# A change to a kernel

A Trainium2 kernel in raw Bass for eight cores. Each change is traced through the code before it is run; then its result is given, and at the end why.

## The inputs

From the reference program:

~~~python
D_MODEL = 1024
BATCH = 8
SEQ = 2048
DEPTH = 2
DEC_BATCH = 128
DEC_SEQ = 4
PAST_LEN = 16384
D_PLE = 256
EPS = 1e-6
A_GROUPS = 4
D_A = D_MODEL // 2
A_CH = D_A // A_GROUPS
CHUNK = 128
D_B = D_MODEL // 2
CONV_W = 3
C_GROUPS = 4
D_C = D_MODEL // 2
C_CH = D_C // C_GROUPS
POOL_WINDOWS = (2, 4, 8, 16)
MAX_WIN = 16
N_BRANCH = 3
SPLITS = (D_A, 2 * D_A, 2 * D_A + D_B, 2 * D_A + 2 * D_B, 2 * D_A + 3 * D_B, 2 * D_A + 3 * D_B + D_C)
D_IN_TOTAL = 2 * D_A + 3 * D_B + D_C + N_BRANCH * D_MODEL
D_FF = 2816
def setup_inputs(seed: int = 0) -> dict:
    key = jax.random.key(seed)
    ks = iter(jax.random.split(key, 48))
    def nrm(shape, scale):
        return jax.random.normal(next(ks), shape, jnp.float32) * scale
    def gain(shape):
        return 1.0 + nrm(shape, 0.05)
    L = DEPTH
    return {
        'x_prompt': nrm((BATCH, SEQ, D_MODEL), 1.0),
        'x_sample': nrm((DEC_BATCH, DEC_SEQ, D_MODEL), 1.0),
        'state_conv': nrm((L, DEC_BATCH, CONV_W - 1, D_B), 1.0),
        'state_pool': nrm((L, DEC_BATCH, MAX_WIN - 1, D_C), 1.0),
        'p_prompt': nrm((L, BATCH, SEQ, D_PLE), 1.0),
        'p_sample': nrm((L, DEC_BATCH, DEC_SEQ, D_PLE), 1.0),
        'g_ffn1': gain((L, D_MODEL)),
        'w_ffn1_up': nrm((L, D_MODEL, 2 * D_FF), D_MODEL ** -0.5),
        'w_ffn1_down': nrm((L, D_FF, D_MODEL), D_FF ** -0.5),
        'g_mix': gain((L, D_MODEL)),
        'w_in': nrm((L, D_MODEL, D_IN_TOTAL), D_MODEL ** -0.5),
        'a_ln_g': gain((L, D_A)),
        'a_ln_b': nrm((L, D_A), 0.02),
        'a_ws': nrm((L, A_GROUPS, CHUNK, CHUNK), 0.5 * CHUNK ** -0.5),
        'a_bs': 1.0 + nrm((L, A_GROUPS, CHUNK), 0.1),
        'a_out': nrm((L, D_A, D_MODEL), D_A ** -0.5),
        'b_conv': nrm((L, CONV_W, D_B), CONV_W ** -0.5),
        'b_out': nrm((L, D_B, D_MODEL), D_B ** -0.5),
        'c_w': nrm((L, C_GROUPS, C_CH, C_CH), C_CH ** -0.5),
        'c_scale': 1.0 + nrm((L, D_C), 0.1),
        'c_out': nrm((L, D_C, D_MODEL), D_C ** -0.5),
        'w_o': nrm((L, D_MODEL, D_MODEL), D_MODEL ** -0.5),
        'g_ffn2': gain((L, D_MODEL)),
        'w_ffn2_up': nrm((L, D_MODEL, 2 * D_FF), D_MODEL ** -0.5),
        'w_ffn2_down': nrm((L, D_FF, D_MODEL), D_FF ** -0.5),
        'g_ple': gain((L, D_MODEL)),
        'w_ple_gate': nrm((L, D_MODEL, D_MODEL), D_MODEL ** -0.5),
        'w_ple_proj': nrm((L, D_PLE, D_MODEL), D_PLE ** -0.5),
        'g_final': gain((D_MODEL,)),
    }
~~~

## The kernel

This version passes the check below. Parts that the changes do not touch are left out, as marked.

~~~python
import numpy as np
from contextlib import ExitStack
import concourse.bass as bass
import concourse.mybir as mybir
from concourse.bass_utils import run_bass_kernel_spmd
F32 = mybir.dt.float32
BF16 = mybir.dt.bfloat16
AF = mybir.ActivationFunctionType
ALU = mybir.AluOpType
L = 2
D = 1024
DFF = 2816
NF = DFF // 128
DIN = 6144
EPS = 1e-6
NUNIT = 20
UNIT = 1024
NTA = 3
NV = 56
TT = 1088
HEAD = 4
TAIL = 3
LAGS = {"down": (0, 1), "wo": (0, 2), "ple": (1, 2)}
APPLIES = {"down": 8, "wo": 2, "ple": 2, "up": 4, "u": 8, "xc": 8}
G_FFN1, G_MIX, G_FFN2, G_PLE, C_SCALE, B_CONV, LN_G, LN_B = 0, 8, 16, 24, 32, 36, 48, 52
MERGED = [4, 5, 6, 7, 16, 17, 18, 19]
BRANCHES = (1, 2, 0)
BRANCH_ROW = (0, 8, 12)
RSTDX_ENDS = [(4, 8), (3, 6, 9)]
GROUPS = [[(0, 512), (512, 512)], [(0, 384), (384, 384), (768, 320)]]
PARTS = [[[("p", 0, 512)]] * 2, [[("p", 0, 384)]] * 2 + [[("p", 0, 256), ("s", 256, 64)]]]
BLOCKS = [[[0, 1, 2, 3], [4, 5, 6, 7]], [[0, 1, 2], [3, 4, 5], [6, 7, 8]]]
NBLK = [8, 9]
def group_of(t, i):
    return next(g for g, b in enumerate(BLOCKS[t]) if i in b)
def block(i):
    return i * 128, (64 if i == 8 else 128)
class Tally:
    def __init__(self):
        self.sems, self.value, self.after, self.make = {}, {}, {}, None
    def restart(self):
        self.value = {}
    def sem(self, name):
        if name not in self.sems:
            self.sems[name] = self.make(name)
        return self.sems[name]
    def tick(self, name, *key, by=1):
        self.value[name] = self.value.get(name, 0) + by
        self.after[name, key] = self.value[name]
        return self.sem(name), by
    def land(self, name, *key):
        return self.tick(name, *key, by=16)
    def done(self, name, *key):
        return self.sem(name), self.after.get((name, key), 1)
class Ring:
    def __init__(self):
        self.turn, self.held, self.at = 0, {}, {}
    def take(self, among, key, freed_by):
        i = among[self.turn % len(among)]
        self.turn += 1
        self.at[key] = (i, self.held.get(i))
        self.held[i] = freed_by
class CountingWalk:
    def matmul(self, *a, **k):
        return self
# ... lines 66 to 68 left out
    def __init__(self, e):
        self.e, self.seen = e, {}
    def wait_ge(self, sem, n):
        if self.seen.get(sem.num, 0) < n:
            self.seen[sem.num] = n
            self.e.wait_ge(sem, n)
def build_nc():
    nc = bass.Bass("TRN2", target_bir_lowering=False)
    def din(name, shape):
        return nc.dram_tensor(name, list(shape), F32, kind="ExternalInput").ap()
    def dout(name, shape):
        return nc.dram_tensor(name, list(shape), F32, kind="ExternalOutput").ap()
# ... lines 81 to 98 left out
    T = Tally()
    tick, land, done = T.tick, T.land, T.done
    banks_ring, ringA, ringB, ringX, ringR = Ring(), Ring(), Ring(), Ring(), Ring()
# ... lines 102 to 104 left out
        def ffn(w):
            for f in range(NF):
                slabs["up", t, l, w, f] = [(w_up[w][l, :, o + f * 128:o + (f + 1) * 128], 8, 128) for o in (0, DFF)]
            for d in range(8):
                slabs["down", t, l, w, d] = [(w_dn[w][l, a * 128:b * 128, d * 128:(d + 1) * 128], b - a, 128)
                                             for a, b in ((0, 8), (8, 16), (16, NF))]
        def by_chunk(name, src, o, n):
            for j in range(n):
                slabs[name, t, l, j] = [(src[l, :, o + j * 128:o + (j + 1) * 128], 8, 128)]
# ... lines 114 to 141 left out
    def send():
        while len(sent) < len(parts):
            n = len(sent)
            if n >= NUNIT and parts[n - NUNIT][0] not in last_use:
                return
            sent.append(parts[n])
            steps.append(("load", parts[n], last_use[parts[n - NUNIT][0]] if n >= NUNIT else None))
    def free_slab(key, event):
        last_use[key] = event
        send()
    def schedule():
        squares, sums, applies, jobs = [], [], [], []
        age = [0]
        def add(*step):
            steps.append(step)
        def item(*step):
            steps.append(step)
            age[0] += 1
            while squares and squares[0][0] <= age[0]:
                add("sq", *squares.pop(0)[1])
            while sums and sums[0][0] <= age[0]:
                stat()
            for _ in range(min(len(applies), APPLIES.get(step[0], 0))):
                add("apply", *applies.pop(0))
            if jobs:
                for job in jobs.pop(0):
                    run_job(*job)
        def stat():
            t, n, d, g = sums.pop(0)[1]
            while any(entry[1] == (t, n, d, g) for entry in squares):
                add("sq", *squares.pop(0)[1])
            add("stat", t, n, d, g)
            if d == 7 and n == 8:
                add("rstdf", t, g)
            elif d == 7:
                scale(t, n, g)
        def scale(t, n, g):
            ringR.take(range(2), (t, n, g), ("apply", t, n, g, 7))
            add("rstd", t, n, g)
            for c in range(8):
                applies.append((t, n, g, c))
        def need(t, n, g):
            while any(entry[1][:2] == (t, n) and entry[1][3] == g for entry in sums):
                stat()
            while (t, n, g, 7) in applies:
                add("apply", *applies.pop(0))
        def after_x(kind, t, n, d, g):
            sq_lag, sum_lag = LAGS[kind]
            sums.append((age[0] + sum_lag, (t, n, d, g)))
            if sq_lag:
                squares.append((age[0] + sq_lag, (t, n, d, g)))
            else:
                add("sq", t, n, d, g)
        def bank(key, freed_by):
            banks_ring.take(free_banks, key, freed_by)
        def run_job(what, *k):
            if what == "xsq":
                ringX.take(range(3), ("xsq",) + k, ("xsq",) + k)
                add("xsq", *k)
            elif what == "h":
                ringX.take(range(3), ("hb",) + k, ("htr",) + k)
                bank(("htr",) + k, ("hev",) + k)
                add("h", *k)
            elif what == "x":
                bank(("xtr",) + k + (0,), ("xcpa",) + k)
                bank(("xtr",) + k + (1,), ("xcpd",) + k)
                add("x", *k)
            elif what == "y":
                t, i = k
                si = stage_turn[0] % 2
                stage_turn[0] += 1
                bank(("ytr", t, i, 0), ("ycp", t, i, 0))
                bank(("ytr", t, i, 1), ("ycp", t, i, 1))
                add("ystore", t, i, si, stage_hold[si])
                stage_hold[si] = (f"yout{si}", t, i)
            elif what == "biases":
                add("setup_mask")
                bank(("wsum", 0), ("biasmat", 0))
                bank(("wsum", 1), ("biasmat", 1))
                bank(("bdsum",), ("biassmat",))
                add("biases")
            else:
                add(what, *k)
        free_banks[:] = range(6)
        add("setup")
        for i in range(4):
            add("xload", 0, i)
        add("gain_rows", 0)
        send()
        for i in range(4, 8):
            add("xload", 0, i)
        add("setup_loads")
        for i in range(4):
            run_job("xsq", 0, i)
        run_job("rstdx", 0, 0, 4)
        for i in range(4):
            run_job("h", 0, i)
        jobs += [[("xsq", 0, 4), ("xsq", 0, 5)], [("xsq", 0, 6), ("xsq", 0, 7), ("rstdx", 0, 4, 8)],
                 [("h", 0, 4), ("h", 0, 5)], [("h", 0, 6), ("h", 0, 7)], [("x", 0, 0)], [("x", 0, 1)], [("biases",)]]
        jobs += [[("x", 0, i)] for i in range(2, 8)]
        for t in range(2):
            G = GROUPS[t]
            ng = len(G)
            grp = range(ng)
            def ffn(l, w, t=t, ng=ng, grp=grp):
                n = 4 * l + 2 * w
                def up(f, g):
                    k = (t, l, w, f, g)
                    bank(("up_g",) + k, ("silu",) + k)
                    bank(("up_u",) + k, ("act",) + k)
                    ringA.take(range(NTA), ("silu",) + k, ("act",) + k)
                    need(t, n, g)
                    item("up", *k)
# ... lines 255 to 272 left out
                p_left = list(range(NBLK[t])) if w == 0 else []
                def down(d, g):
                    k = (t, l, w, d, g)
                    bank(("down",) + k, ("res",) + k)
                    item("down", *k)
                    after_x("down", t, n + 1, d, g)
                    if p_left:
                        i = p_left.pop(0)
                        bank(("ptr", t, l, i), ("pcopy", t, l, i))
                        add("pload", t, l, i)
# ... lines 283 to 291 left out
            def mixer(l, t=t, ng=ng, grp=grp):
                pcs_due = []
                def pc():
                    k = pcs_due.pop(0)
                    bank(("pc",) + k, ("pcs",) + k)
                    add("pc", *k)
# ... lines 298 to 324 left out
                def sgate():
                    k = sg_due.pop(0)
                    bank(("sg",) + k, ("sgb",) + k)
                    ringB.take(range(2), ("sgb",) + k, ("sgmul",) + k)
                    add("sgate", *k)
# ... lines 330 to 373 left out
                for g in grp:
                    for d in range(8):
# ... lines 376 to 378 left out
                        if g == ng - 1:
                            free_slab(("wo", t, l, d), ("wo", t, l, d, g))
            def ple(l, t=t, ng=ng, grp=grp):
                for g in grp:
                    need(t, 4 * l + 3, g)
# ... lines 384 to 395 left out
            for l in range(L):
                ffn(l, 0)
                mixer(l)
                ffn(l, 1)
                if l == L - 1:
                    assert not jobs
                    if t == 0:
                        add("gain_rows", 1)
                        for i in range(9):
                            add("xload", 1, i)
                        jobs += [[], [], [], [], [], [], [("xsq", 1, 0)], [("xsq", 1, 1)],
                                 [("xsq", 1, 2)], [("rstdx", 1, 0, 3)], [("h", 1, 0)], [("h", 1, 1)], [("h", 1, 2)],
                                 [("xsq", 1, 3)], [("xsq", 1, 4)], [("xsq", 1, 5)],
                                 [("rstdx", 1, 3, 6)], [("h", 1, 3), ("h", 1, 4)], [("h", 1, 5), ("xsq", 1, 6)], [("xsq", 1, 7)],
                                 [("xsq", 1, 8)], [("rstdx", 1, 6, 9)], [("h", 1, 6), ("h", 1, 7)], [("h", 1, 8)],
                                 [("y", 0, 0)], [("y", 0, 1)], [("x", 1, 0)], [("y", 0, 2)]]
                        for i in range(1, 6):
                            jobs += [[("x", 1, i)], [("y", 0, i + 2)]]
                        jobs += [[("x", 1, i)] for i in range(6, 9)]
                    else:
                        jobs += [[]] * 10 + [[("y", 1, i)] for i in range(3)] + [[]] * 5 + [[("y", 1, i)] for i in range(3, 6)]
                ple(l)
            if t == 0:
                bank_at["stat_bank"] = (5, banks_ring.held[5])
                free_banks[:] = range(5)
# ... lines 421 to 426 left out
    with ExitStack() as es:
        def sb(name, shape, dt=F32):
            return es.enter_context(nc.sbuf_tensor("sb_" + name, list(shape), dt))
        xT = sb("xT", [128, 8, TT])
        hT = sb("hT", [128, 8, TT], BF16)
        R = sb("R", [128, 22, TT], BF16)
        pT = sb("pT", [128, 2, TT], BF16)
        units = [sb(f"unit{i}", [128, UNIT], BF16) for i in range(NUNIT)]
        stage = [sb(f"stage{i}", [128, D]) for i in range(2)]
# ... lines 436 to 450 left out
        scr = sb("scr", [128, 1]); epsb = sb("epsb", [128, 1])
# ... lines 452 to 457 left out
        gfin = sb("gfin", [128, D])
# ... lines 459 to 461 left out
        banks = [es.enter_context(nc.psum_tensor(f"bank{i}", [128, 512], F32)) for i in range(8)]
        T.make = lambda name: es.enter_context(nc.semaphore("s_" + name))
# ... lines 464 to 468 left out
        gain_rows = levs[:, :, :].rearrange("p a t -> p (a t)")[:, 0:D]
        lng, lnb = stage[0][0:64, 0:512], stage[0][0:64, 512:1024]
        banks_bf = [b[:, :].bitcast(BF16) for b in banks]
        def slab_views(key):
            return [units[unit_of[key, q]][:, 0:kc * c].rearrange("p (k c) -> p k c", c=c) for q, (_, kc, c) in enumerate(slabs[key])]
        def part_in(key, q):
            return done(f"unit{unit_of[key, q]}", key, q)
        def v_block(i):
            return R[:64, 20, 0:512] if i == 8 else v_rows[:, i * 512:(i + 1) * 512]
        def vcol(l, off, c):
            o = l * NV + off + c
            return vec_sb[:, o:o + 1]
        def gain_col(n, c):
            return vcol(n // 4, (G_FFN1, G_MIX, G_FFN2, G_PLE)[n % 4], c)
        def cols(t, g):
            c0, n = GROUPS[t][g]
            return c0, n, slice(c0, c0 + n)
        def stat_bank(g):
            return banks[7 - g]
        def x_rows(i):
            return R[:, 4 + 2 * i:6 + 2 * i, :].rearrange("p a t -> p (a t)").bitcast(F32)[:block(i)[1], 0:D]
        def square(t, g, d):
            c0, n = GROUPS[t][g]
            if t:
                return R[:, d, c0:c0 + n]
            if g == 0:
                return R[:, d // 2, (d % 2) * 512:(d % 2) * 512 + 512]
            rows = (cinp[:, :] if d < 4 else xcs[:, :, :].rearrange("p a t -> p (a t)")).bitcast(BF16)
            return rows[:, (d % 4) * 512:(d % 4) * 512 + 512]
        def h_rows(key):
            return xcb[xcb_at[key][0]][:, :].bitcast(BF16)[:block(key[2])[1], 0:D]
        def xsrc(t, i):
            return (xs, 64) if i == 8 else (xp[t * 1024 + i * 128:t * 1024 + (i + 1) * 128, :], 128)
        def tensor_program(e):
            w = Waits(e)
            def take(*key):
                b, freed = bank_at[key]
                if freed:
                    w.wait_ge(*done(*freed))
                return banks[b]
            def chain(out, pairs, each=None):
                last = None
                for i, (lt, rh) in enumerate(pairs):
                    if each:
                        w.wait_ge(*done(*each(i)))
                    last = e.matmul(out, lt, rh, start=(i == 0), stop=(i == len(pairs) - 1))
                return last
            def weights(*key):
                for q in range(len(slabs[key])):
                    w.wait_ge(*part_in(key, q))
                return slab_views(key)
            def from_h(t, nn, g, b, wt, cs, m):
                pairs = [(wt[:, kk, 0:m], hT[:, kk, cs]) for kk in range(8)]
                if nn == 0:
                    w.wait_ge(*done("hev", t, BLOCKS[t][g][-1]))
                    return chain(b, pairs)
                return chain(b, pairs, lambda kk: ("apply", t, nn, g, kk))
            for st in steps:
                kind, k = st[0], st[1:]
                if kind == "h":
                    t, i = k
                    _, m = block(i)
                    w.wait_ge(*done("ident"))
                    w.wait_ge(*done("hb", *k))
                    b = banks_bf[bank_at[("htr",) + k][0]]
                    take("htr", *k)
                    src = h_rows(("hb",) + k)
                    for c in range(8):
                        last = e.transpose(b[:, c * 128:c * 128 + m], src[:, c * 128:(c + 1) * 128], ident_bf[:m, :m])
                    last.then_inc(*tick("htr", *k))
                elif kind == "x":
                    t, i = k
# ... lines 541 to 555 left out
                elif kind == "stat":
# ... lines 557 to 559 left out
                    if nn == 8:
                        if d == 7:
                            for i in BLOCKS[t][g]:
                                t0, m = block(i)
                                o = t0 - c0
                                last = chain(stat_bank(g)[:m, i:i + 1], [(square(t, g, c)[:, o:o + m], ones_bf[:, 0:1]) for c in range(8)])
                            last.then_inc(*tick("stat8", t, g))
                        continue
                    if (t, nn, d, g) == (1, 1, 0, 2):
# ... lines 569 to 668 left out
                elif kind == "wo":
# ... lines 670 to 673 left out
                    chain(b[:, :n], [(wt[:, kk, :], R[:, MERGED[kk], cs]) for kk in range(8)],
                          lambda kk: ("mg", t, l, kk, g, BRANCHES[2])).then_inc(*tick("wo", *k))
                elif kind == "ple":
                    t, l, d, g = k
# ... lines 678 to 686 left out
                elif kind == "ystore":
# ... lines 688 to 690 left out
                    for hh in range(2):
                        b = take("ytr", t, i, hh)
                        for c in range(4):
                            last = e.transpose(b[:m, c * 128:(c + 1) * 128], xT[:, 4 * hh + c, t0:t0 + m], ident[:, :])
                        last.then_inc(*tick("ytr", t, i, hh))
        def scalar_program(e):
            w = Waits(e)
            def tmpA_for(*key):
                i, freed = tmpA_at[key]
                if freed:
                    w.wait_ge(*done(*freed))
                return tmpA[i]
            def bank_of(*key):
                w.wait_ge(*done(*key))
                return banks[bank_at[key][0]]
            for st in steps:
                kind, k = st[0], st[1:]
                if kind == "xsq":
# ... lines 709 to 711 left out
                    if freed:
                        w.wait_ge(*done(*freed))
                    w.wait_ge(*done(f"xin{i}", t, i))
                    w.wait_ge(*done("consts"))
                    e.activation(out=h_rows(("xsq",) + k), in_=x_rows(i), func=AF.Square, accum_out=xsum[:m, t, i:i + 1]).then_inc(*tick("xsq", *k))
                elif kind == "rstdx":
                    t, lo, hi = k
                    w.wait_ge(*done("xsq", t, hi - 1))
                    e.activation(out=rstdx[:, t, lo:hi], in_=xsum[:, t, lo:hi], func=AF.Ln, bias=epsb[:, 0:1], scale=1.0 / 1024.0).then_inc(*tick("lnx", t, hi))
                    w.wait_ge(*done("lnx", t, hi))
                    e.activation(out=rstdx[:, t, lo:hi], in_=rstdx[:, t, lo:hi], func=AF.Exp, scale=-0.5).then_inc(*tick("rstdx", t, hi))
                elif kind == "h":
                    t, i = k
                    t0, m = block(i)
                    if t == 1 and i < 8:
                        w.wait_ge(*done("pg", 0, L - 1, 7, i // 4))
                    w.wait_ge(*done("htr", *k))
                    src = banks_bf[bank_at[("htr",) + k][0]].rearrange("p (c t) -> p c t", t=128)[:, :, :m]
                    e.activation(out=hT[:, :, t0:t0 + m], in_=src, func=AF.Copy).then_inc(*tick("hev", *k))
                elif kind == "x":
                    t, i = k
                    t0, m = block(i)
                    src = bank_of("xtr", t, i, 0)[:, :].rearrange("p (c t) -> p c t", t=128)[:, :, :m]
                    if t == 1 and i < 8:
                        w.wait_ge(*done("ytr", 0, i, 1))
                    e.activation(out=xT[:, 0:4, t0:t0 + m], in_=src, func=AF.Copy).then_inc(*tick("xcpa", t, i))
                elif kind == "rstdf":
                    t, g = k
                    w.wait_ge(*done("stat8", t, g))
                    blks = BLOCKS[t][g]
                    for lo, hi, m in ((blks[0], min(blks[-1] + 1, 8), 128), (8, blks[-1] + 1, 64)):
                        if lo < hi:
                            e.activation(out=rstdf[:m, t, lo:hi], in_=stat_bank(g)[:m, lo:hi], func=AF.Ln, bias=epsb[:m, 0:1]).then_inc(*tick("lnf", t, hi))
                            w.wait_ge(*done("lnf", t, hi))
                            last = e.activation(out=rstdf[:m, t, lo:hi], in_=rstdf[:m, t, lo:hi], func=AF.Exp, scale=-0.5)
                    last.then_inc(*tick("rstdf", *k))
                elif kind == "sq":
                    t, nn, d, g = k
# ... lines 750 to 758 left out
                    else:
                        dst = (R if nn % 4 == 0 else hT)[:, d, cs]
                    e.activation(out=dst, in_=xT[:, d, cs], func=AF.Square).then_inc(*tick("sq", *k))
                elif kind == "rstd":
                    t, nn, g = k
# ... lines 764 to 767 left out
                    if freed:
                        w.wait_ge(*done(*freed))
                    w.wait_ge(*done("stat", t, nn, g))
                    e.activation(out=rstd[i][:, :n], in_=stat_bank(g)[:, :n], func=AF.Ln, bias=epsb[:, 0:1], scale=1.0).then_inc(*tick("ln", *k))
                    w.wait_ge(*done("ln", *k))
                    e.activation(out=rstd[i][:, :n], in_=rstd[i][:, :n], func=AF.Exp, scale=-0.5).then_inc(*tick("rstd", *k))
                elif kind == "up":
                    n = cols(k[0], k[4])[1]
                    src = bank_of("up_g", *k)
                    e.activation(out=tmpA_for("silu", *k)[:, :n], in_=src[:, :n], func=AF.Silu).then_inc(*tick("silu", *k))
                elif kind == "pload":
                    t, l, i = k
                    t0, m = block(i)
                    src = bank_of("ptr", *k)[:, 0:256].rearrange("p (k c) -> p k c", c=128)[:, :, :m]
                    e.activation(out=pT[:, :, t0:t0 + m], in_=src, func=AF.Copy).then_inc(*tick("pcopy", *k))
                elif kind == "state":
                    l = k[0]
                    for q, (m, dst) in enumerate(((32, cins[:, :, 0:32]), (120, xcs[:, :, 0:120]), (120, xcs[:, :, 120:240]))):
                        src = bank_of("sttr", l, q)[:, :].rearrange("p (j c) -> p j c", c=128)[:, :, :m]
                        e.activation(out=dst, in_=src, func=AF.Copy).then_inc(*tick("stcopy", l, q))
                elif kind == "u":
                    t, l, j, g = k
                    c0, n, cs = cols(t, g)
                    src = bank_of("u", *k)
                    e.activation(out=R[:, j, cs], in_=src[:, :n], func=AF.Gelu_apprx_tanh).then_inc(*tick("ugelu", *k))
                elif kind == "v":
                    t, l, i = k
# ... lines 795 to 797 left out
                    if i == 8 and l:
                        w.wait_ge(*done("va_out", l - 1))
                    e.activation(out=dst, in_=src[:m, :], func=AF.Gelu_apprx_tanh, accum_out=vstat[:m, i, 0:1]).then_inc(*tick("vgelu", *k))
                    w.wait_ge(*done("vgelu", *k))
                    e.activation(out=tmpA_for("vsq", *k)[:m, :], in_=dst, func=AF.Square, accum_out=vstat[:m, i, 1:2]).then_inc(*tick("vsq", *k))
                elif kind == "vstats":
                    w.wait_ge(*done("vvar", *k))
                    e.activation(out=vstat[:, :, 7], in_=vstat[:, :, 4], func=AF.Ln).then_inc(*tick("vln", *k))
                    w.wait_ge(*done("vln", *k))
                    e.activation(out=vstat[:, :, 5], in_=vstat[:, :, 7], func=AF.Exp, scale=-0.5).then_inc(*tick("vexp", *k))
                elif kind == "vn":
                    t, l, i = k
                    _, m = block(i)
                    w.wait_ge(*done("vnmr", t, l))
                    src = vg_s[:, :] if i == 8 else v_block(i)
                    e.activation(out=v_block(i), in_=src, func=AF.Identity, scale=vstat[:m, i, 5:6], bias=vstat[:m, i, 6:7]).then_inc(*tick("vn", *k))
                    if i == 8:
                        w.wait_ge(*done("vn", *k))
# ... lines 816 to 820 left out
                elif kind == "xc":
# ... lines 822 to 824 left out
                    if freed:
                        w.wait_ge(*done(*freed))
                    for what, o, n in PARTS[t][g]:
                        dst = xcb[i][:, 15:15 + n] if what == "p" else xcs[:, j, 240:304]
                        last = e.activation(out=dst, in_=src[:, o:o + n], func=AF.Copy)
                    last.then_inc(*tick("xccopy", *k))
                elif kind == "pc":
# ... lines 832 to 834 left out
                    w.wait_ge(*done("vec"))
                    e.activation(out=R[:, 12 + j, cs], in_=src[:, :n], func=AF.Copy, scale=vcol(l, C_SCALE, j)).then_inc(*tick("pcs", *k))
                elif kind in ("trc", "trp"):
                    l, freed = k
                    w.wait_ge(*done(kind, l))
                    w.wait_ge(*done(*freed))
                    m0, m1 = (2, 32) if kind == "trc" else (15, 64)
                    e.activation(out=stage[1][0:m0, 0:512], in_=banks[bank_at[kind, l, 0][0]][0:m0, :], func=AF.Copy)
                    e.activation(out=stage[1][0:m1, 512:1024], in_=banks[bank_at[kind, l, 1][0]][0:m1, :], func=AF.Copy).then_inc(*tick(kind + "_copy", l))
                elif kind == "merge":
                    n = cols(k[0], k[3])[1]
                    src = bank_of("gate", *k)
                    e.activation(out=tmpA_for("gsig", *k)[:, :n], in_=src[:, :n], func=AF.Sigmoid).then_inc(*tick("gsig", *k))
                elif kind == "ple":
                    n = cols(k[0], k[3])[1]
                    src = bank_of("pg", *k)
                    e.activation(out=tmpA_for("psig", *k)[:, :n], in_=src[:, :n], func=AF.Sigmoid).then_inc(*tick("psig", *k))
        def vector_program(e):
            w = Waits(e)
            taps_before = pool_before = None
            def tmpB_for(*key):
                i, freed = tmpB_at[key]
                if freed:
                    w.wait_ge(*done(*freed))
                return tmpB[i]
            def bank_of(*key):
                w.wait_ge(*done(*key))
                return banks[bank_at[key][0]]
            for st in steps:
# ... lines 864 to 886 left out
                                                          op0=ALU.mult, op1=ALU.add)
                        last.then_inc(*tick("biasmat", l))
                    b = bank_of("bdsum")
                    for l in range(L):
                        for j in range(4):
                            js, bs = slice(j * 64, (j + 1) * 64), slice((4 * l + j) * 64, (4 * l + j + 1) * 64)
                            last = e.scalar_tensor_tensor(out=biass[:, l, js], in0=b[:, bs], scalar=lnb_k[:, l, j:j + 1], in1=biass[:, l, js],
                                                          op0=ALU.mult, op1=ALU.add)
                    last.then_inc(*tick("biassmat"))
                elif kind == "h":
                    t, i = k
                    m = block(i)[1]
                    freed = xcb_at[("hb",) + k][1]
                    if freed:
                        w.wait_ge(*done(*freed))
                    w.wait_ge(*done("g1in", t))
                    w.wait_ge(*done("rstdx", t, next(hi for hi in RSTDX_ENDS[t] if i < hi)))
                    e.scalar_tensor_tensor(out=h_rows(("hb",) + k), in0=x_rows(i), scalar=rstdx[:m, t, i:i + 1], in1=gain_rows[:m, :],
                                           op0=ALU.mult, op1=ALU.mult).then_inc(*tick("hb", *k))
                elif kind == "x":
                    t, i = k
                    t0, m = block(i)
                    src = bank_of("xtr", t, i, 1)[:, :].rearrange("p (c t) -> p c t", t=128)[:, :, :m]
                    if t == 1 and i < 8:
                        w.wait_ge(*done("ytr", 0, i, 1))
                    e.tensor_copy(out=xT[:, 4:8, t0:t0 + m], in_=src).then_inc(*tick("xcpd", t, i))
                elif kind == "apply":
# ... lines 914 to 919 left out
                                           op0=ALU.mult, op1=ALU.mult).then_inc(*tick("apply", *k))
                elif kind == "up":
                    t, l, wh, f, g = k
                    c0, n, cs = cols(t, g)
                    w.wait_ge(*done("silu", *k))
                    if l == 0 and wh == 0:
                        if f >= 4 and (f - 4) // 2 < NBLK[t]:
                            w.wait_ge(*done("xtr", t, (f - 4) // 2, 1))
                        elif t == 1 and f < 4:
                            w.wait_ge(*done("stat8", 0, 1))
                    b = bank_of("up_u", *k)
                    e.tensor_tensor(out=R[:, f, cs], in0=tmpA[tmpA_at[("silu",) + k][0]][:, :n], in1=b[:, :n], op=ALU.mult).then_inc(*tick("act", *k))
                elif kind == "down":
                    t, l, wh, d, g = k
                    c0, n, cs = cols(t, g)
                    b = bank_of("down", *k)
                    if l == 0 and wh == 0:
                        w.wait_ge(*done("xcpa", t, BLOCKS[t][g][-1]))
                        w.wait_ge(*done("xcpd", t, BLOCKS[t][g][-1]))
                    e.scalar_tensor_tensor(out=xT[:, d, cs], in0=b[:, :n], scalar=0.5, in1=xT[:, d, cs],
                                           op0=ALU.mult, op1=ALU.add).then_inc(*tick("res", *k))
                elif kind == "vstats":
                    t, l = k
                    w.wait_ge(*done("consts"))
                    w.wait_ge(*done("vsq", t, l, NBLK[t] - 1))
                    e.tensor_scalar(out=vstat[:, :, 2], in0=vstat[:, :, 0], scalar1=1.0 / 512.0, scalar2=None, op0=ALU.mult).then_inc(*tick("vmean", *k))
                    e.tensor_tensor(out=vstat[:, :, 3], in0=vstat[:, :, 0], in1=vstat[:, :, 0], op=ALU.mult).then_inc(*tick("vsum2", *k))
                    w.wait_ge(*done("vsum2", *k))
# ... lines 948 to 1001 left out
                elif kind == "xc":
# ... lines 1003 to 1016 left out
                    for what, po, m in PARTS[t][g]:
# ... lines 1018 to 1026 left out
                        for q in range(1, j + 2):
                            kk, lo = (2 ** (q - 1)) * sh, (2 ** q - 1) * sh
                            dst = lev[(q - 1) % 2][:, 0:tot]
                            if q > 1:
                                w.wait_ge(*done("lev", k, what, q - 1))
                            e.tensor_tensor(out=dst[:, lo:tot], in0=cur[:, lo:tot], in1=cur[:, lo - kk:tot - kk], op=ALU.add).then_inc(*tick("lev", k, what, q))
                            cur = dst
                        w.wait_ge(*done("lev", k, what, j + 1))
                        out = R[:, 16 + j, c0 + po:c0 + po + m]
                        if t == 0 and g == 0:
# ... lines 1037 to 1067 left out
                elif kind == "merge":
# ... lines 1069 to 1076 left out
                    else:
# ... lines 1078 to 1081 left out
                        dst = acc[:, :n] if br == BRANCHES[1] else R[:, MERGED[d], cs]
                        e.tensor_tensor(out=dst, in0=acc[:, :n], in1=ta[:, :n], op=ALU.add).then_inc(*tick("mg", *k))
                elif kind == "wo":
                    t, l, d, g = k
# ... lines 1086 to 1091 left out
                    tb = tmpB_for("pmul", *k)
                    w.wait_ge(*done("psig", *k))
                    b = bank_of("pp", *k)
                    e.tensor_tensor(out=tb[:, :n], in0=tmpA[tmpA_at[("psig",) + k][0]][:, :n], in1=b[:, :n], op=ALU.mult).then_inc(*tick("pmul", *k))
                    w.wait_ge(*done("pmul", *k))
                    e.tensor_tensor(out=xT[:, d, cs], in0=xT[:, d, cs], in1=tb[:, :n], op=ALU.add).then_inc(*tick("padd", *k))
                elif kind == "ystore":
                    t, i, si, freed = k
                    _, m = block(i)
                    w.wait_ge(*done(*freed))
                    w.wait_ge(*done("gfin"))
                    w.wait_ge(*done("rstdf", t, group_of(t, i)))
                    for hh in range(2):
                        b = bank_of("ytr", t, i, hh)
                        hs = slice(hh * 512, hh * 512 + 512)
                        e.scalar_tensor_tensor(out=stage[si][:m, hs], in0=b[:m, :], scalar=rstdf[:m, t, i:i + 1], in1=gfin[:m, hs],
                                               op0=ALU.mult, op1=ALU.mult).then_inc(*tick("ycp", t, i, hh))
        def gpsimd_program(e):
            w = Waits(e)
            for st in steps:
                kind, k = st[0], st[1:]
                if kind == "setup":
                    e.memset(ones_f, 1.0).then_inc(*tick("ones"))
                    w.wait_ge(*done("ones"))
                    e.affine_select(out=ident[:], in_=ones_f, pattern=[[1, 128]], compare_op=ALU.is_equal, fill=0.0, base=0,
                                    channel_multiplier=-1)
                    e.affine_select(out=ident_bf[:], in_=ones_f, pattern=[[1, 128]], compare_op=ALU.is_equal, fill=0.0, base=0,
                                    channel_multiplier=-1).then_inc(*tick("ident"))
                    e.affine_select(out=mask, in_=ones_f, pattern=[[1, 128]], compare_op=ALU.is_ge, fill=0.0, base=0,
                                    channel_multiplier=-1).then_inc(*tick("mask"))
                    e.memset(ones_bf[:], 1.0 / 1024.0)
                    e.memset(epsb[:], EPS)
                    for j in range(4):
                        win = 2 ** (j + 1)
                        e.memset(invcnt[:, j, win - 1:16], 1.0 / win)
                        for q in range(win - 1):
                            e.memset(invcnt[:, j, q:q + 1], 1.0 / (q + 1))
                    e.memset(vstat[:], 1.0)
                    e.memset(xsum[:], 1.0)
                    e.memset(hist_p[:], 0.0)
                    e.memset(hist_c[:], 0.0).then_inc(*tick("consts"))
                    e.dma_start(out=cw_b[:], in_=c_w.rearrange("l g c d -> c l g d")).then_inc(*land("cw"))
                elif kind == "load":
                    (key, q), event = k
                    if event:
                        w.wait_ge(*done(*event))
                    src = slabs[key][q][0]
                    e.dma_start(out=slab_views(key)[q], in_=src.rearrange("(k p) c -> p k c", p=128)).then_inc(*land(f"unit{unit_of[key, q]}", key, q))
                elif kind == "vn" and k[2] == 8:
                    l = k[1]
                    w.wait_ge(*done("lnin", l))
                    w.wait_ge(*done("vhat", l))
                    e.tensor_tensor(out=vg_s[:, :], in0=vg_s[:, :], in1=lng, op=ALU.mult).then_inc(*tick("vgain", l))
                    w.wait_ge(*done("vgain", l))
                    e.tensor_tensor(out=vg_s[:, :], in0=vg_s[:, :], in1=lnb, op=ALU.add).then_inc(*tick("va", l))
        def sync_program(e):
            w = Waits(e)
            for st in steps:
                kind, k = st[0], st[1:]
                if kind == "gain_rows":
                    t = k[0]
                    if t:
                        w.wait_ge(*done("pfin", 0, L - 1, 3, 1))
                    e.dma_start(out=gain_rows, in_=g1_d.partition_broadcast(128)).then_inc(*land("g1in", t))
                elif kind == "setup_loads":
                    e.dma_start(out=vec_sb[:], in_=vecs).then_inc(*land("vec"))
                    e.dma_start(out=wsT_f, in_=wsT_d.rearrange("l g s t -> s (l g) t")).then_inc(*land("wsin"))
                    e.dma_start(out=bd_f, in_=bd_d.rearrange("l g s t -> s (l g) t")).then_inc(*land("bdin"))
                    for l in range(L):
                        e.dma_start(out=bias4[:, l, :], in_=bias4_d[l].partition_broadcast(128)).then_inc(*land("biasin"))
                        e.dma_start(out=biass[:, l, :], in_=biass_d[l].partition_broadcast(128)).then_inc(*land("biasin"))
                    e.dma_start(out=gfin[:], in_=gfin_d.partition_broadcast(128)).then_inc(*land("gfin"))
                elif kind == "xload":
                    t, i = k
                    src, m = xsrc(t, i)
                    if t:
                        w.wait_ge(*done("down", 0, L - 1, 1, 7, len(GROUPS[0]) - 1))
                    e.dma_start(out=x_rows(i), in_=src).then_inc(*land(f"xin{i}", t, i))
                elif kind == "pload":
                    t, l, i = k
                    if i >= 2:
                        w.wait_ge(*done("ptr", t, l, i - 2))
                    elif l or t:
                        pt, pl = (t, 0) if l else (t - 1, 1)
                        w.wait_ge(*done("ptr", pt, pl, NBLK[pt] - 1))
                    src = ps_[l, :, :] if i == 8 else pp[l, t * 1024 + i * 128:t * 1024 + (i + 1) * 128, :]
                    e.dma_start(out=pstage[i % 2][:block(i)[1], :], in_=src).then_inc(*land(f"pin{i % 2}", t, l, i))
                elif kind == "state_in":
                    l, freed0, freed1 = k
                    w.wait_ge(*done(*freed0))
                    w.wait_ge(*done(*freed1))
                    e.dma_start(out=stage[0][0:32, 0:512], in_=sconv[l]).then_inc(*land("state", l, 0))
                    e.dma_start(out=stage[0][0:120, 512:1024], in_=spool[l, 0:120, :]).then_inc(*land("state", l, 1))
                    e.dma_start(out=stage[1][0:120, 0:512], in_=spool[l, 120:240, :]).then_inc(*land("state", l, 2))
                    e.dma_start(out=pool_s[l, 0:176, :], in_=spool[l, 64:240, :]).then_inc(*land("keep_out", l))
                elif kind == "lnin":
                    l = k[0]
                    w.wait_ge(*done("sttr", l, 1))
                    e.dma_start(out=lng, in_=lng_d[l].partition_broadcast(64)).then_inc(*land("lnin", l, 0))
                    e.dma_start(out=lnb, in_=lnb_d[l].partition_broadcast(64)).then_inc(*land("lnin", l))
                elif kind == "vn" and k[2] == 8:
                    l = k[1]
                    w.wait_ge(*done("va", l))
                    e.dma_start(out=va_s[l], in_=vg_s[:, :]).then_inc(*land("va_out", l))
                elif kind in ("trc", "trp"):
                    l = k[0]
                    w.wait_ge(*done(kind + "_copy", l))
                    d0, d1, m0, m1 = (conv_p[l], conv_s[l], 2, 32) if kind == "trc" else (pool_p[l], pool_s[l, 176:240, :], 15, 64)
                    e.dma_start(out=d0, in_=stage[1][0:m0, 0:512]).then_inc(*land(kind + "_out", l, 0))
                    e.dma_start(out=d1, in_=stage[1][0:m1, 512:1024]).then_inc(*land(kind + "_out", l))
                elif kind == "ystore":
                    t, i, si, _ = k
                    _, m = block(i)
                    w.wait_ge(*done("ycp", t, i, 1))
                    dst = ys if i == 8 else yp[t * 1024 + i * 128:t * 1024 + (i + 1) * 128, :]
                    e.dma_start(out=dst, in_=stage[si][:m, :]).then_inc(*land(f"yout{si}", t, i))
            for name in ("keep_out", "va_out", "trc_out", "trp_out", "yout0", "yout1"):
                w.wait_ge(T.sem(name), T.value[name])
        programs = (tensor_program, scalar_program, vector_program, gpsimd_program, sync_program)
        for program in programs:
            program(CountingWalk())
        T.restart()
        with nc.Block() as blk:
            blk.tensor(tensor_program)
            blk.scalar(scalar_program)
            blk.vector(vector_program)
# ... lines 1218 to 1268 left out
_NC_CACHE = {}
# ... lines 1270 to 1287 left out
~~~

## The check

Each version is built for the chip and then run in the instruction-level simulator with its race detector on. The run must end, and the outputs must be finite and agree with the reference within bounds. A version can fail by a data race, a semaphore race, a deadlock, NaN or inf, wrong values, a read of memory that it has not written, or a refusal by the build. The simulator fills memory that was never written with NaN and refuses most reads of bytes that still belong to an earlier tile.

## Change 1, to the kernel above

~~~diff
--- before.py
+++ after.py
@@ -20,7 +20,7 @@
 TT = 1088
 HEAD = 4
 TAIL = 3
-LAGS = {"down": (0, 1), "wo": (0, 2), "ple": (1, 2)}
+LAGS = {"down": (0, 1), "wo": (0, 2), "ple": (1, 3)}
 APPLIES = {"down": 8, "wo": 2, "ple": 2, "up": 4, "u": 8, "xc": 8}
 G_FFN1, G_MIX, G_FFN2, G_PLE, C_SCALE, B_CONV, LN_G, LN_B = 0, 8, 16, 24, 32, 36, 48, 52
 MERGED = [4, 5, 6, 7, 16, 17, 18, 19]
@@ -198,8 +198,10 @@
             if what == "xsq":
                 ringX.take(range(3), ("xsq",) + k, ("xsq",) + k)
                 add("xsq", *k)
+            elif what == "hb":
+                ringX.take(range(3), ("hb",) + k, ("htr",) + k)
+                add("hb", *k)
             elif what == "h":
-                ringX.take(range(3), ("hb",) + k, ("htr",) + k)
                 bank(("htr",) + k, ("hev",) + k)
                 add("h", *k)
             elif what == "x":
@@ -208,14 +210,16 @@
                 add("x", *k)
             elif what == "y":
                 t, i = k
+                bank(("ytr", t, i, 0), ("ycp", t, i, 0))
+                bank(("ytr", t, i, 1), ("ycp", t, i, 1))
+                if t == 1 and i >= 2:
+                    add("ystore", t, i, i, None)
+                    return
                 si = stage_turn[0] % 2
                 stage_turn[0] += 1
-                bank(("ytr", t, i, 0), ("ycp", t, i, 0))
-                bank(("ytr", t, i, 1), ("ycp", t, i, 1))
                 add("ystore", t, i, si, stage_hold[si])
                 stage_hold[si] = (f"yout{si}", t, i)
             elif what == "biases":
-                add("setup_mask")
                 bank(("wsum", 0), ("biasmat", 0))
                 bank(("wsum", 1), ("biasmat", 1))
                 bank(("bdsum",), ("biassmat",))
@@ -224,21 +228,25 @@
                 add(what, *k)
         free_banks[:] = range(6)
         add("setup")
-        for i in range(4):
+        add("xload", 0, 0)
+        add("gain_rows", 0)
+        for i in range(1, 4):
             add("xload", 0, i)
-        add("gain_rows", 0)
         send()
         for i in range(4, 8):
             add("xload", 0, i)
-        add("setup_loads")
         for i in range(4):
             run_job("xsq", 0, i)
         run_job("rstdx", 0, 0, 4)
         for i in range(4):
+            run_job("hb", 0, i)
+        for i in range(4):
             run_job("h", 0, i)
-        jobs += [[("xsq", 0, 4), ("xsq", 0, 5)], [("xsq", 0, 6), ("xsq", 0, 7), ("rstdx", 0, 4, 8)],
-                 [("h", 0, 4), ("h", 0, 5)], [("h", 0, 6), ("h", 0, 7)], [("x", 0, 0)], [("x", 0, 1)], [("biases",)]]
-        jobs += [[("x", 0, i)] for i in range(2, 8)]
+        jobs += [[("xsq", 0, 4), ("xsq", 0, 5)], [("xsq", 0, 6), ("xsq", 0, 7), ("rstdx", 0, 4, 8), ("hb", 0, 4), ("hb", 0, 5)],
+                 [("h", 0, 4), ("hb", 0, 6), ("h", 0, 5), ("hb", 0, 7)], [("h", 0, 6), ("h", 0, 7)]]
+        jobs += [[("x", 0, i)] for i in range(8)]
+        jobs[5].append(("setup_loads",))
+        jobs += [[], [], [], [], [("setup_mask",)], [], [], [("biases",)]]
         for t in range(2):
             G = GROUPS[t]
             ng = len(G)
@@ -403,12 +411,13 @@
                         add("gain_rows", 1)
                         for i in range(9):
                             add("xload", 1, i)
-                        jobs += [[], [], [], [], [], [], [("xsq", 1, 0)], [("xsq", 1, 1)],
-                                 [("xsq", 1, 2)], [("rstdx", 1, 0, 3)], [("h", 1, 0)], [("h", 1, 1)], [("h", 1, 2)],
-                                 [("xsq", 1, 3)], [("xsq", 1, 4)], [("xsq", 1, 5)],
-                                 [("rstdx", 1, 3, 6)], [("h", 1, 3), ("h", 1, 4)], [("h", 1, 5), ("xsq", 1, 6)], [("xsq", 1, 7)],
-                                 [("xsq", 1, 8)], [("rstdx", 1, 6, 9)], [("h", 1, 6), ("h", 1, 7)], [("h", 1, 8)],
-                                 [("y", 0, 0)], [("y", 0, 1)], [("x", 1, 0)], [("y", 0, 2)]]
+                        jobs += [[], [], [], [], [("xsq", 1, 0)], [("xsq", 1, 1)], [("xsq", 1, 2)], [("rstdx", 1, 0, 3)],
+                                 [("hb", 1, 0)], [("hb", 1, 1)], [("h", 1, 0), ("hb", 1, 2)], [("h", 1, 1)],
+                                 [("h", 1, 2), ("xsq", 1, 3)], [("xsq", 1, 4)], [("xsq", 1, 5)], [("rstdx", 1, 3, 6)],
+                                 [("hb", 1, 3), ("hb", 1, 4), ("xsq", 1, 6)], [("h", 1, 3), ("h", 1, 4), ("hb", 1, 5), ("xsq", 1, 7)],
+                                 [("h", 1, 5), ("xsq", 1, 8)], [("rstdx", 1, 6, 9)],
+                                 [("hb", 1, 6), ("hb", 1, 7)], [("h", 1, 6), ("h", 1, 7), ("hb", 1, 8)], [("h", 1, 8)], [("y", 0, 0)],
+                                 [("y", 0, 1)], [("x", 1, 0)], [("y", 0, 2)]]
                         for i in range(1, 6):
                             jobs += [[("x", 1, i)], [("y", 0, i + 2)]]
                         jobs += [[("x", 1, i)] for i in range(6, 9)]
@@ -495,6 +504,8 @@
                 return R[:, d // 2, (d % 2) * 512:(d % 2) * 512 + 512]
             rows = (cinp[:, :] if d < 4 else xcs[:, :, :].rearrange("p a t -> p (a t)")).bitcast(BF16)
             return rows[:, (d % 4) * 512:(d % 4) * 512 + 512]
+        def y_rows(t, i, si):
+            return x_rows(i) if si >= 2 else stage[si][:block(i)[1], :]
         def h_rows(key):
             return xcb[xcb_at[key][0]][:, :].bitcast(BF16)[:block(key[2])[1], 0:D]
         def xsrc(t, i):
@@ -737,6 +748,7 @@
                     e.activation(out=xT[:, 0:4, t0:t0 + m], in_=src, func=AF.Copy).then_inc(*tick("xcpa", t, i))
                 elif kind == "rstdf":
                     t, g = k
+                    e.activation(out=scr[:, 0:1], in_=epsb[:, 0:1], func=AF.Ln)
                     w.wait_ge(*done("stat8", t, g))
                     blks = BLOCKS[t][g]
                     for lo, hi, m in ((blks[0], min(blks[-1] + 1, 8), 128), (8, blks[-1] + 1, 64)):
@@ -893,7 +905,7 @@
                             last = e.scalar_tensor_tensor(out=biass[:, l, js], in0=b[:, bs], scalar=lnb_k[:, l, j:j + 1], in1=biass[:, l, js],
                                                           op0=ALU.mult, op1=ALU.add)
                     last.then_inc(*tick("biassmat"))
-                elif kind == "h":
+                elif kind == "hb":
                     t, i = k
                     m = block(i)[1]
                     freed = xcb_at[("hb",) + k][1]
@@ -1098,13 +1110,14 @@
                 elif kind == "ystore":
                     t, i, si, freed = k
                     _, m = block(i)
-                    w.wait_ge(*done(*freed))
+                    if freed:
+                        w.wait_ge(*done(*freed))
                     w.wait_ge(*done("gfin"))
                     w.wait_ge(*done("rstdf", t, group_of(t, i)))
                     for hh in range(2):
                         b = bank_of("ytr", t, i, hh)
                         hs = slice(hh * 512, hh * 512 + 512)
-                        e.scalar_tensor_tensor(out=stage[si][:m, hs], in0=b[:m, :], scalar=rstdf[:m, t, i:i + 1], in1=gfin[:m, hs],
+                        e.scalar_tensor_tensor(out=y_rows(t, i, si)[:, hs], in0=b[:m, :], scalar=rstdf[:m, t, i:i + 1], in1=gfin[:m, hs],
                                                op0=ALU.mult, op1=ALU.mult).then_inc(*tick("ycp", t, i, hh))
         def gpsimd_program(e):
             w = Waits(e)
@@ -1130,6 +1143,7 @@
                     e.memset(xsum[:], 1.0)
                     e.memset(hist_p[:], 0.0)
                     e.memset(hist_c[:], 0.0).then_inc(*tick("consts"))
+                elif kind == "setup_loads":
                     e.dma_start(out=cw_b[:], in_=c_w.rearrange("l g c d -> c l g d")).then_inc(*land("cw"))
                 elif kind == "load":
                     (key, q), event = k
@@ -1154,6 +1168,7 @@
                         w.wait_ge(*done("pfin", 0, L - 1, 3, 1))
                     e.dma_start(out=gain_rows, in_=g1_d.partition_broadcast(128)).then_inc(*land("g1in", t))
                 elif kind == "setup_loads":
+                    w.wait_ge(*done("up_u", 0, 0, 0, HEAD - 1, 0))
                     e.dma_start(out=vec_sb[:], in_=vecs).then_inc(*land("vec"))
                     e.dma_start(out=wsT_f, in_=wsT_d.rearrange("l g s t -> s (l g) t")).then_inc(*land("wsin"))
                     e.dma_start(out=bd_f, in_=bd_d.rearrange("l g s t -> s (l g) t")).then_inc(*land("bdin"))
@@ -1166,6 +1181,9 @@
                     src, m = xsrc(t, i)
                     if t:
                         w.wait_ge(*done("down", 0, L - 1, 1, 7, len(GROUPS[0]) - 1))
+                    elif i >= 4:
+                        for q in range(2):
+                            w.wait_ge(*part_in(("up", 0, 0, 0, 0), q))
                     e.dma_start(out=x_rows(i), in_=src).then_inc(*land(f"xin{i}", t, i))
                 elif kind == "pload":
                     t, l, i = k
@@ -1204,8 +1222,8 @@
                     _, m = block(i)
                     w.wait_ge(*done("ycp", t, i, 1))
                     dst = ys if i == 8 else yp[t * 1024 + i * 128:t * 1024 + (i + 1) * 128, :]
-                    e.dma_start(out=dst, in_=stage[si][:m, :]).then_inc(*land(f"yout{si}", t, i))
-            for name in ("keep_out", "va_out", "trc_out", "trp_out", "yout0", "yout1"):
+                    e.dma_start(out=dst, in_=y_rows(t, i, si)).then_inc(*land(f"yout{si}", t, i))
+            for name in ("keep_out", "va_out", "trc_out", "trp_out") + tuple(f"yout{i}" for i in range(9)):
                 w.wait_ge(T.sem(name), T.value[name])
         programs = (tensor_program, scalar_program, vector_program, gpsimd_program, sync_program)
         for program in programs:
~~~

### Trace

1. The hunks, in order:
 - `LAGS["ple"]` goes from (1, 2) to (1, 3), so `stat` steps for ple sums are emitted later.
 - `h` is split into `hb` (vector, xcb slot) and `h` (transpose, PSUM bank).
 - `y` for t=1, i>=2 stages in `x_rows(i)` with no `stage_hold`.
 - `setup_mask` becomes its own job.
 - The opening xload and gain_rows order changes, `setup_loads` moves into `jobs[5]`, and `biases` comes later.
 - The t=1 job list is rewritten.
 - `y_rows` is added, plus a dummy `Ln` into `scr`.
 - The vector branch is renamed to `hb`, and `ystore` makes its `freed` wait optional.
 - The `cw` load moves to `setup_loads`.
 - Sync waits are added on `up_u` and on unit parts.
 - The final waits cover `yout0` to `yout8`.

2. Does emitting all four `hb` before the four `h` lock the xcb ring at the start? Turns 0 to 3 give xsq0..3 slots 0,1,2,0. Then hb0 gets 1, hb1 gets 2, hb2 gets 0, and hb3 gets 1, freed by `htr 0,0`. Vector waits at hb3 while the tensor engine does h0, which needs only hb0. After that xsq4 takes slot 2 (htr1), xsq5 slot 0 (htr2), xsq6 slot 1 (htr3), xsq7 slot 2 (xsq4), hb4 slot 0 (xsq5), hb5 slot 1 (xsq6), hb6 slot 2 (xsq7). hb7 takes slot 0 (htr4), whose h4 step stands before hb7. The ring moves.

3. Does `setup_loads` on sync stall something it depends on? It follows item 6 and waits `done("up_u", 0, 0, 0, 3, 0)`. Vector's `bank_of("up_u", *k)` uses that same name and key form (t,l,w,f,g), so the name exists. The sync steps before it are x loads: blocks 4 to 7 wait the two parts of `("up",0,0,0,0)`, which gpsimd loads with no dependence on sync. The up items of group 0 wait for `hev` of block 3, and all that the tensor engine needs from sync up to the fourth of them is loaded before `setup_loads`, so sync proceeds. `cw` now goes out on gpsimd in the same step under the same semaphore. Whether `wsT_f`, `bd_f` and `mask` share bytes with something written before item 16 or 19 lies in left-out lines.

4. Is `x_rows(i)` free for y staging at t=1? For i=2 it is R rows 8 and 9; for i=8, rows 20 and 21. Squares for t=1 with nn=8 use R rows 0 to 7. The last reader of the higher rows is the ffn2 down of l=1, whose results precede every ple value, and `ystore` waits `rstdf`. Each block has its own rows, so no earlier store can still hold them. `yout2` to `yout8` are each landed once before the final wait reads `T.value`. This holds.

5. What does lag 3 do to the last ple sum of t=0? From `item` and `after_x`: a step is added, `age` rises, and only then are sums with due <= age emitted. Ple for t=0, l=1 runs two groups of eight d, taken as 16 items (the body is partly left out). Call the last one item 16. Its sum, key (0, 8, 7, 1), is due at 16+2=18 before the change and 16+3=19 after it. Items 17, 18 and 19 are the first three `up` steps of t=1, called up1, up2 and up3. So `stat 0,8,7,1`, the only step that ticks `stat8 0,1`, was emitted after up2 and before that item's jobs; now it comes after up3.

6. Could `need` flush it sooner? In `up`, `need(t, n, g)` is `need(1, 0, g)`. It matches only entries beginning (1, 0), so (0, 8) is untouched. No printed line between ple and ffn empties `sums`.

7. Who waits for `stat8 0,1`? Besides scalar in `rstdf`, whose step comes right after the stat, vector, in `up`: with l == 0 and wh == 0, `elif t == 1 and f < 4: w.wait_ge(*done("stat8", 0, 1))`. That guards R rows 0 to 3, which hold the squares of group 0. So act(up1), with f=0, blocks the vector program until the tensor engine runs the stat.

8. What stands in the tensor program between up1 and that stat? Job indices in the new t=1 list: 0 to 3 empty, 4 to 6 xsq, 7 rstdx, 8 hb0, 9 hb1, 10 h0 and hb2, 11 h1, 12 h2 and xsq3, 13 xsq4, 14 xsq5, 15 rstdx, 16 `hb 3, hb 4, xsq 6`, 17 `h 3, h 4, hb 5, xsq 7`. Index n is popped after item n+1. Index 16 thus follows up1, and index 17 follows up2.
 - Tensor order: up1, up2, h3, h4, up3, then the stat.
 - Vector order: act(up1), hb3, hb4, act(up2), and so on.

9. Does tensor's h3 get past? It does `w.wait_ge(*done("hb", *k))` for (1, 3). hb3 stands on vector behind act(up1), each engine's program being written in step order. act(up1) waits `stat8 0,1`. The stat stands behind h3 on the tensor engine. That is a closed cycle: h3, hb3, act(up1), stat8, h3. With lag 2 the stat came after up2 but before the h3 job, so the cycle was open.

10. Does a bank wait close a second cycle, should job alignment be looser than counted? With five free banks from position a: up1 takes a and a+1, up2 takes a+2 and a+3, h3 takes a+4, h4 takes a. up3's `up_g` then takes a+1, held until act(up1). The tensor engine would stop at up3 as well, still ahead of the stat. Both routes end at the same missing increment.

11. Could another increment satisfy the wait? `stat8` ticks once per group: `stat8 0,0` makes 1 and `stat8 0,1` makes 2. The wait is for 2, so group 0's tick does not release it.

12. Remaining places. The t=1 xcb slots of the hb and xsq jobs past this point (hb5 after htr3, xsq7 after htr4, xsq8 after xsq6, hb6 after htr5, hb7 after xsq7, hb8 after xsq8) are ordered by steps. The dummy `Ln` writes `scr` from `epsb`, which was set in setup and covered by the scalar engine's earlier `consts` wait. Neither adds a fault.

13. Weighing: the stall depends on no timing, because the step lists fix it. It rests on ple's left-out body giving one item per (g, d) with `after_x` following, and on no unseen flush of `sums` after it. No data or value fault was found ahead of it. The forecast is that tensor, vector and then the other engines wait for ever at the start of the second pass.

Verdict before the run: it deadlocks (chance of passing: 10 in 100).

### Result

The version deadlocked.

~~~text
DeadlockException: Deadlock detected!
simulate(): machine quiescent with 5 timeline(s) still parked — deadlock:
  Core 0: DVE waits for PE, PE waits for DVE.
  Core 0: DVE is stuck at I-27937 (EventSemaphore, just before kernel.py:943): s_stat8 (Sem184) is 1 and must be >= 2. PE I-8910 (Matmult, kernel.py:525) would add 1, but comes 71 instructions after I-8839, where PE is stuck; 3 more instructions would add to it.
  Core 0: PE is stuck at I-8839 (EventSemaphore, just before kernel.py:548): s_hb (Sem101) is 11 and must be >= 12. DVE I-27942 (TensorScalarPtr, kernel.py:916) would add 1, but comes 5 instructions after I-27937, where DVE is stuck; 5 more instructions would add to it.
  Core 0: SP is stuck at I-32524 (EventSemaphore, just before kernel.py:1225): s_ycp (Sem187) is 0 and must be >= 2. DVE I-27979 (TensorScalarPtr, kernel.py:1120) would add 1, but comes 42 instructions after I-27937, where DVE is stuck; 33 more instructions would add to it.
  Core 0: PL is stuck at I-31866 (EventSemaphore, just before kernel.py:1153): s_up_u (Sem107) is 178 and must be >= 185. PE I-8877 (Matmult, kernel.py:525) would add 1, but comes 38 instructions after I-8839, where PE is stuck; 261 more instructions would add to it.
  Core 0: ACT is stuck at I-23421 (EventSemaphore, just before kernel.py:741): s_htr (Sem102) is 11 and must be >= 12. PE I-8847 (Matmult, kernel.py:548) would add 1, but comes 8 instructions after I-8839, where PE is stuck; 5 more instructions would add to it.
~~~

## Trying a fix

Step 9 found it: `s_stat8` 1 of 2, `s_hb` 11 of 12 are act(up1) and h3. Rows 0 to 3 hold only group 0's squares, so vector needs `stat8 0,0`. Waiting for that keeps lag 3 and the jobs, and opens step 10's bank route.

~~~diff
--- before.py
+++ after.py
@@ -939,5 +939,5 @@
                             w.wait_ge(*done("xtr", t, (f - 4) // 2, 1))
                         elif t == 1 and f < 4:
-                            w.wait_ge(*done("stat8", 0, 1))
+                            w.wait_ge(*done("stat8", 0, 0))
                     b = bank_of("up_u", *k)
                     e.tensor_tensor(out=R[:, f, cs], in0=tmpA[tmpA_at[("silu",) + k][0]][:, :n], in1=b[:, :n], op=ALU.mult).then_inc(*tick("act", *k))
~~~

`stat8 0,0` is already counted, so act(up1) runs, hb3 follows and h3 lets the tensor engine reach the last stat. Group 1's squares lie in `cinp` and `xcs`, which `act` does not write. The risk is an unprinted vector or scalar write of those two that leaned on the larger count, or a race in the moved setup loads or in the new staging rows that the stop hid. Both look less likely than a pass. Chance of passing: 80 in 100.

The patched version passed the check.

The run confirms that vector's first `up` of t=1 can pass with the smaller count; it does not show the chip's behaviour, since the patched version was not run on one. The patch cures the fault: group 0's rows stay guarded, and lag 3 and the job lists stay, so nothing is given up. No hunk was run alone, so none is proven separately. The forecast's remark on unprinted writes of `cinp` and `xcs` is a guess at left-out lines.

## Why change 1 failed

The deciding rule comes from the code: each engine's program is in order, so two engines stop for good when each waits for something behind the other's wait. In `item`, due sums are emitted before `jobs.pop(0)`, so lag 2 had put `stat 0,8,7,1` ahead of the second `up` item's job `("h", 1, 3)`. A chip would be harmed too: the Trainium skill's page on debugging hangs names an unsatisfiable set of semaphore waits as a cause.

The trace in hindsight. The forecast was right. Steps 5, 8 and 9 decided it, and they hold. Two details in step 3 are off. 16 and 19 are job indices, so by step 8's own rule `setup_mask` and `biases` follow items 17 and 20. The sync steps before `setup_loads` are not only x loads: `gain_rows` 0 is among them, and for t=0 it waits for nothing. The forecast rests on neither.

The result confirms the alignment that step 5 took from ple's left-out body. `s_up_u` is 178, which is 176 for t=0 plus two. From I-8877 to I-8910 is 33 instructions, room for one wait and 4 blocks of 8 matmuls, so the stat directly follows up3.

Step 10's second route through the banks was not reached in the failing run. Step 3's doubt about left-out byte sharing drew no complaint in the patched version, which keeps those hunks. The wait for `stat8 0,1` also stands in the original kernel.

To carry over. When a lag or job list moves a producing step later in in-order engine programs, find every wait on its semaphore and check that no engine must pass that wait before the producer's queue can reach the step. Check too that the wait names the group whose bytes it protects.
